# A change to a kernel

A Trainium2 kernel in raw Bass. Each change is traced through the code before it is run; then its result is given, and at the end why.

## The inputs

From the reference program:

~~~python
D_MODEL = 1024
BATCH = 1
SEQ = 512
DEPTH = 1
DEC_BATCH = 8
DEC_SEQ = 8
PAST_LEN = 4096
PAGE_SIZE = 128
ATT_HEADS = 4
ATT_HEAD_DIM = 64
ATT_V_DIM = 2 * ATT_HEAD_DIM
ATT_WIDTH = ATT_HEADS * ATT_V_DIM
SSD_HEADS = 8
SSD_HEAD_DIM = 64
SSD_WIDTH = SSD_HEADS * SSD_HEAD_DIM
SSD_GROUPS = 2
D_STATE = 128
CONV_W = 4
CONV_DIM = SSD_WIDTH + 2 * SSD_GROUPS * D_STATE
SSD_CHUNK = 128
MIX_WIDTH = ATT_WIDTH + SSD_WIDTH
IN_WIDTH = 3 * ATT_WIDTH + SSD_WIDTH + CONV_DIM + SSD_HEADS
SPLITS = [ATT_WIDTH, 2 * ATT_WIDTH, 3 * ATT_WIDTH, 3 * ATT_WIDTH + SSD_WIDTH,
          3 * ATT_WIDTH + SSD_WIDTH + CONV_DIM]
D_FF = 4 * D_MODEL
N_BUCKETS = 32
MAX_DISTANCE = 128
MAX_EXACT = N_BUCKETS // 2
Q_BLOCK = 128
EPS = 1e-6
kernel_name = "hymba_diffattn_ssd_decoder_step"
F32 = jnp.float32
~~~

The reference program's inputs, by name, type and shape:

~~~text
x_prompt: float32 [1, 512, 1024]
x_sample: float32 [8, 8, 1024]
cache_k: float32 [1, 320, 128, 4, 2, 64]
cache_v: float32 [1, 320, 128, 4, 128]
state_conv: float32 [1, 8, 3, 1024]
state_ssm: float32 [1, 8, 8, 64, 128]
page_table: int32 [8, 32]
c_prompt: float32 [1, 1024]
c_sample: float32 [8, 1024]
rel_bias: float32 [32, 4]
w_ada: float32 [1, 1024, 6144]
b_ada: float32 [1, 6144]
g_mix: float32 [1, 1024]
g_ffn: float32 [1, 1024]
w_in: float32 [1, 1024, 3080]
w_out: float32 [1, 1024, 1024]
lam_q1: float32 [1, 64]
lam_k1: float32 [1, 64]
lam_q2: float32 [1, 64]
lam_k2: float32 [1, 64]
subln_g: float32 [1, 128]
conv_w: float32 [1, 4, 1024]
conv_b: float32 [1, 1024]
dt_bias: float32 [1, 8]
a_log: float32 [1, 8]
d_skip: float32 [1, 8]
ssd_norm_g: float32 [1, 512]
w_up: float32 [1, 1024, 4096]
w_down: float32 [1, 4096, 1024]
g_final: float32 [1024]
~~~

## The kernel

This version passes the check below. Parts that the changes do not touch are left out, as marked.

~~~python
from contextlib import ExitStack
import concourse.bass as bass
from concourse import mybir
F32 = mybir.dt.float32
F32R = mybir.dt.float32r
I32 = mybir.dt.int32
ALU = mybir.AluOpType
ACT = mybir.ActivationFunctionType
AX = mybir.AxisListType.X
P = 128
D = 1024
KT = D // P
TP, NB, DT = 512, 8, 8
TS = NB * DT
T = TP + TS
HF = T // 2
MT = TP // P
PAGES, PAGE = 32, 128
H, HD, VD = 4, 64, 128
SH, SP_, NS, GR = 8, 64, 128, 2
CONV = SH * SP_ + 2 * GR * NS
XT_, BT_ = 4, 4
NF = 4 * D // P
TAB = 384
OFF = 127
BIG = -1.0e30
EPS = 1e-6
IT = 256
IP = 4
SLOTS = 4
SLOT = KT * IT
XPW = 3 + TP + NB * (DT + 3)
C_BADA, C_GMIX, C_GFFN, C_GFIN, C_CB, C_CW, C_SSD, C_SUB = 0, 48, 56, 64, 72, 80, 112, 116
NROW = 117
K_ID, K_ONE, K_NM, K_NMS, K_BLK = 0, P, 2 * P, 3 * P, 3 * P + TS
K_SUM = K_BLK + NB
K_N = K_SUM + 9
NBIAS = DT + PAGE
class Tally:
    def __init__(self, sem):
        self.sem, self.n = sem, 0
    def up(self, ins):
        ins.then_inc(self.sem, 1)
        self.n = self.n + 1
def link(eng, ins, tally):
    tally.up(ins)
    eng.wait_ge(tally.sem, tally.n)
def program(nc, a, o, scratch):
    ctx = ExitStack()
    with ctx:
        def sb(name, shape):
            return ctx.enter_context(nc.sbuf_tensor(name, shape, F32))
        sems = {}
        def S(name):
            if name not in sems:
                sems[name] = ctx.enter_context(nc.semaphore(name))
            return sems[name]
        SETUP_ACT = {"silu_exp": 1, "alog_exp": 2, "lam_exp": 3}
        SETUP_DVE = {"silu_rows": 1, "ct_ready": 2, "lam_prod": 3, "lam_ready": 4, "tables_ready": 5, "prefix_ready": 6}
        SETUP_PS = {"ct_ps": 1, "cols_ps": 2, "lam_ps": 3, "tables_ps": 4, "cs_ps": 5}
        SSD_PS = {"tok_ps": 1, "dec_ps": 2, "final_ps": 3}
        def twin(name, shape):
            with ExitStack() as place:
                rounded = place.enter_context(nc.sbuf_tensor(name + "_r", shape, F32R))
            return sb(name, shape), rounded
# ... lines 66 to 76 left out
        small = sb("small", [P, 64])
# ... lines 78 to 82 left out
        def at(off, *shape, parts=P, of=arena):
            n = 1
            for s in shape:
                n *= s
            v = of[0:parts, off:off + n]
            if len(shape) == 2:
                v = v.rearrange("p (a b) -> p a b", b=shape[1])
            if len(shape) == 3:
                v = v.rearrange("p (a b c) -> p a b c", b=shape[1], c=shape[2])
            if len(shape) == 4:
                v = v.rearrange("p (a b c d) -> p a b c d", b=shape[1], c=shape[2], d=shape[3])
            return v
        def at_r(off, *shape):
            return at(off, *shape, of=arena_r)
        kT = at(0, H, T)
# ... lines 98 to 102 left out
        qT = at(13272, H, TP)
        TMP = 15320
# ... lines 105 to 114 left out
        wrev = at(TMP, H, 2 * P)
        wb = at(TMP + 1024, H, 2 * P)
# ... lines 117 to 137 left out
        NK = PAGES * PAGE
        DEC = 8448
# ... lines 140 to 148 left out
        UH = NF // 2
# ... lines 150 to 160 left out
        ident = cst[:, K_ID:K_ID + P]
        ones = cst[:, K_ONE:K_ONE + P]
        bk = [ctx.enter_context(nc.psum_tensor(f"bank{i}", [P, 512], F32)) for i in range(8)]
        def norm_banks(k):
            return (bk[0], bk[1]) if k == 2 else (bk[6], bk[7])
        def ffn_banks(ph, c, t):
            b = 4 * ph if c is None else 4 * ((c + 1 + ph) % 2)
            return bk[b + 2 * t], bk[b + 2 * t + 1]
        n_in = 12
        N_ADA1, N_ADA2 = 8, 16
        I_IN = N_ADA1
        I_ADA2 = I_IN + n_in
        I_DEC = I_ADA2 + N_ADA2
        BODY = ["K0", "K1", "V0", "K2", "V1", "K3", "V2", "K4", "V3", "K5", "V4", "K6", "V5", "V6", "K7", "V7"]
        STEPS = ["T0", "T1", "S0", "P0", "V0", "P1", "S1", "T2", "V1", "P2", "S2", "T3", "V2", "P3", "S3", "T4", "V3",
                 "P4", "S4", "T5", "V4", "P5", "S5", "T6", "V5", "P6", "S6", "V6", "P7", "P8", "T7", "V7", "S7"]
        I_LOOP = I_DEC + 8
        I_LAST = I_LOOP + 16 * (NB - 1)
        I_OUT = I_LAST + 8
        I_UP = I_OUT + 4
        N_FFN = 32
        ring_sem = [S(f"ring_loaded{k}") for k in range(SLOTS)]
        def landed(n):
            def upto(lo, hi, inc):
                hi = min(hi, n + 1)
                return sum(inc for m in range(lo, hi) if m % SLOTS == n % SLOTS) if hi > lo else 0
            return upto(0, I_DEC, 16) + upto(I_DEC, I_OUT, 16 * IP) + upto(I_OUT, I_UP + N_FFN + SLOTS, 16)
        def slot_r(n):
            return ring_r[:, (n % SLOTS) * SLOT:(n % SLOTS + 1) * SLOT]
        def slot(n):
            return ring[:, (n % SLOTS) * SLOT:(n % SLOTS + 1) * SLOT]
        def split(n):
            return n - I_IN if n < I_OUT else n_in + n - I_OUT
        def high(n):
            return wh_in[n % 2] if n < I_OUT else wh_ffn[:, n % 2, :]
        def split_high(act, n, i=0, step=0):
            arrived(act, n, i, step)
            if n >= I_OUT + 2 or I_IN + 2 <= n < I_OUT:
                act.wait_ge(S("ring_used"), i * step + (n - 1))
            nc.scalar.activation(high(n), slot(n), ACT.Copy).then_inc(S("w_high"), 1)
        def split_low(v, n, i=0, step=0):
            v.wait_ge(S("w_high"), i * step + (split(n) + 1))
            nc.vector.tensor_tensor(slot_r(n), slot(n), high(n), ALU.subtract).then_inc(S("w_low"), 1)
        def parts(pe, n, i=0, step=0):
            pe.wait_ge(S("w_low"), i * step + (split(n) + 1))
            return [w.rearrange("p (k c) -> p k c", k=KT) for w in (high(n), slot_r(n))]
        def arrived(eng, n, i=0, step=0):
            per = landed(n + step) - landed(n) if step else 0
            eng.wait_ge(ring_sem[n % SLOTS], i * per + landed(n) if step else landed(n))
        def rows4(dram, r0, nk, c0, nc_):
            return dram[r0:r0 + nk * P, c0:c0 + nc_].rearrange("(k p) c -> p k c", p=P)
        def seg(v, s):
            return v[:, s:s + TP], v[:, 3 + TP:XPW].rearrange("p (b w) -> p b w", w=DT + 3)[:, :, s:s + DT]
# ... lines 214 to 216 left out
        def _(sp):
            def free(n, i=None, step=0):
                if i is not None:
                    sp.wait_ge(S("ring_used"), i * step + (n - SLOTS + 1))
                elif n >= SLOTS:
                    sp.wait_ge(S("ring_used"), n - SLOTS + 1)
            def load(n, src, nk=KT, i=None, step=0):
                free(n, i, step)
                sp.dma_start(slot(n).rearrange("p (k c) -> p k c", k=nk), src).then_inc(ring_sem[n % SLOTS], 16)
            for dst, src in ((crow[0:1, :], a["c_prompt"]), (crow[1:9, :], a["c_sample"]), (cst[:, :], a["shape_consts"])):
                sp.dma_start(dst, src).then_inc(S("cond_loaded"), 16)
# ... lines 228 to 259 left out
            f0 = bass.AP(scratch.tensor, scratch.offset, [[1, P], [TAB, H], [1, 2 * P]])
            sp.dma_start(wrev, f0).then_inc(S("bias_loaded"), 16)
            sp.wait_ge(S("near_zero"), 1)
            for h in range(H):
# ... lines 264 to 333 left out
        def _(pool):
# ... lines 335 to 341 left out
            for m in range(5):
                pool.wait_ge(S("kout_ready"), m + 1)
                n = P if m < MT else TS
                dst = o["k_p"][m * P:(m + 1) * P, :] if m < MT else o["k_s"]
# ... lines 346 to 380 left out
        def _(pe):
            mm, tr = pe.matmul, pe.transpose
            def turn_x(k, m, src, banks):
                n = P if m < MT else TS
                for half in range(2):
                    if m >= len(banks) // 2 or k:
                        pe.wait_ge(S("xt_a" if half == 0 else "xt_v"), 5 * k + m - len(banks) // 2 + 1)
                    for f in range(4):
                        ins = tr(banks[(2 * m + half) % len(banks)][:, f * P:f * P + n],
                                 src[0:n, half, f * P:(f + 1) * P], ident[0:n, 0:n])
                    ins.then_inc(S("xt_ps"), 1)
            def norm_sum(k):
                for f in range(KT):
                    pe.wait_ge(S("squares"), KT * k + f + 1)
                    x = hT if k == 0 else sq
                    b0, b1 = norm_banks(k)
                    mm(b0[:, 0:HF], ones, x[:, f, 0:HF], start=(f == 0), stop=(f == KT - 1))
                    ins = mm(b1[:, 0:HF], ones, x[:, f, HF:T], start=(f == 0), stop=(f == KT - 1))
                ins.then_inc(S("ssum"), 1)
            def ada_parts(bank, j, w):
                w = w.rearrange("p (k c) -> p k c", k=KT)
                for f in range(KT):
                    r = 32 * (f % 4)
                    ins = mm(bank[r:r + 9, (j % 2) * IT:(j % 2 + 1) * IT], cT[:, f, :], w[:, f, :],
                             start=(f < 4), stop=(f >= 4))
                ins.then_inc(S("ring_used"), 1)
# ... lines 407 to 427 left out
            pe.wait_ge(S("params_loaded"), 16 * N_PAR)
            tr(bk[6][:, 0:NROW], vrow[0:NROW, :], ident[0:NROW, 0:NROW]).then_inc(S("setup_ps"), 1)
            pe.wait_ge(S("setup_dve"), SETUP_DVE["lam_prod"])
            mm(bk[6][:, 0:2], ones[0:HD, :], small[0:HD, 12:14], start=True, stop=True)
# ... lines 432 to 451 left out
            norm_sum(0)
            def dense(bp, bs, w, c0, m, fs, hi, lo, start=True, stop=True):
                for j, f in enumerate(fs):
                    for k, (a_, b_) in enumerate(((w[0], hi), (w[0], lo), (w[1], hi))):
                        s = start and j == 0 and k == 0
                        e = stop and j == len(fs) - 1 and k == 2
                        mm(bp[0:m, 0:HF], a_[:, j, c0:c0 + m], b_[:, f, 0:HF], start=s, stop=e)
                        ins = mm(bs[0:m, 0:HF], a_[:, j, c0:c0 + m], b_[:, f, HF:T], start=s, stop=e)
                return ins
            def dense_half(bank, half, w, c0, fs, hi, lo, start, stop):
                for j, f in enumerate(fs):
                    for k, (a_, b_) in enumerate(((w[0], hi), (w[0], lo), (w[1], hi))):
                        ins = mm(bank[:, 0:HF], a_[:, f, c0:c0 + P], b_[:, f, half * HF:(half + 1) * HF],
                                 start=start and j == 0 and k == 0, stop=stop and j == len(fs) - 1 and k == 2)
                return ins
            def tok_rows():
                pe.wait_ge(S("rows_ready"), 1)
                for m in range(5):
                    n = P if m < MT else TS
                    for r in range(3):
                        ins = tr(bk[6][0:n, (3 * m + r) * SH:(3 * m + r + 1) * SH], rows[0:SH, r, m * P:m * P + n],
                                 ident[0:SH, 0:SH])
                ins.then_inc(S("ssd_ps"), 1)
                for h in range(SH):
                    ins = mm(bk[7][:, h * 12:(h + 1) * 12], ident[0:SH, h:h + 1].to_broadcast([SH, P]),
                             small[0:SH, 24:36], start=True, stop=True)
                ins.then_inc(S("ssd_ps"), 1)
            def conv_ends():
                pe.wait_ge(S("ends_ready"), 8)
                for c in range(8):
                    ins = tr(bk[c // 4][0:27, (c % 4) * P:(c % 4 + 1) * P], gc[:, c, :], ident)
                ins.then_inc(S("conv_ps"), 1)
                pe.wait_ge(S("conv_rows"), 1)
# ... lines 485 to 517 left out
            for m in range(5):
                n = P if m < MT else TS
                if m >= 2:
                    pe.wait_ge(S("kout_ready"), m - 1)
                for h in range(H):
                    ins = tr(bk[m % 2][0:n, h * P:(h + 1) * P], kT[:, h, m * P:m * P + n], ident)
                ins.then_inc(S("kout_ps"), 1)
            units = [(h, qb) for h in range(H) for qb in range(MT)]
            def ada_item(x):
                if x >= 2 and x % 2 == 0:
                    pe.wait_ge(S("ada_sb"), 2 + N_ADA1 // 2 + x // 2)
                arrived(pe, I_ADA2 + x)
                ada_parts(bk[1], x, slot(I_ADA2 + x))
            def mod_tiles(k):
                if k == 0:
                    pe.wait_ge(S("ada_sb"), 2 + (N_ADA1 + N_ADA2) // 2)
                for t in range(4):
                    ins = mm(bk[1][:, (4 * k + t) * 9:(4 * k + t + 1) * 9], adas2[:, k, t * P:(t + 1) * P],
                             cst[:, K_SUM:K_SUM + 9], start=True, stop=True)
                if k == N_ADA2 // 2 - 1:
                    ins.then_inc(S("mod_ps"), 1)
            def att_scores(x):
                h, qb = units[x]
                nk = (qb + 1) * P
                if x >= 2:
                    pe.wait_ge(S("att_exp"), 2 * (x - 1))
                for j in range(2):
                    ins = mm(bk[2 + 2 * (x % 2) + j][:, 0:nk], qT[64 * j:64 * j + 64, h, qb * P:(qb + 1) * P],
                             kT[64 * j:64 * j + 64, h, 0:nk], start=True, stop=True)
                ins.then_inc(S("att_s"), 1)
            def att_transpose(x):
                h, qb = units[x]
                pe.wait_ge(S("att_p"), x + 1)
                if x >= 2:
                    pe.wait_ge(S("att_pt"), x - 1)
                for kb in range(qb + 1):
                    ins = tr(bk[6 + x % 2][:, kb * P:(kb + 1) * P], pj[:, x % 2, 0, kb * P:(kb + 1) * P], ident)
                ins.then_inc(S("att_t"), 1)
            def att_values(x):
                h, qb = units[x]
                pe.wait_ge(S("att_pt"), x + 1)
                if qb == 0 and h >= 1:
                    pe.wait_ge(S("att_o"), h)
                for kb in range(qb + 1):
                    ins = mm(bk[0][:, qb * P:(qb + 1) * P], vtk[:, kb, h * VD:(h + 1) * VD],
                             pts[:, x % 2, kb * P:(kb + 1) * P], start=(kb == 0), stop=(kb == qb))
                ins.then_inc(S("att_v"), 1)
            pe.wait_ge(S("kout_ready"), 5)
            pe.wait_ge(S("dec_sb"), 1)
            NU = len(units)
            att_scores(0)
            for x in range(NU + 2):
                if x + 1 < NU:
                    att_scores(x + 1)
                if x < NU:
                    ada_item(x)
                if 1 <= x <= NU:
                    att_transpose(x - 1)
                if x >= 2:
                    att_values(x - 2)
            def head_norm(bank, k, n):
                pe.wait_ge(S("att_sq"), k + 1)
                mm(bank[:, 0:n], ones, hT[:, k % H, 0:n], start=True, stop=True).then_inc(S("att_ss"), 1)
            for h in range(H):
                head_norm(bk[2 + h], h, TP)
# ... lines 583 to 615 left out
            def bcast(h):
                if h >= 2:
                    pe.wait_ge(S("cexp"), h - 1)
                sel = ident[0:SH, h:h + 1].to_broadcast([SH, P])
                mm(bk[h % 2][:, :], sel, rows[0:SH, 1, 0:TP], start=True, stop=True)
                mm(bk[2 + h % 2][:, 0:TS], sel, rows[0:SH, 1, TP:T], start=True, stop=True).then_inc(S("cs_bc"), 1)
            def ssd_y(h):
                t, r = h // 2, h % 2
# ... lines 624 to 666 left out
            for t in range(4):
                for q in range(2):
# ... lines 669 to 671 left out
                    mm(bk[4 + q][:, :], xws[:, t * P:(t + 1) * P],
                       bblk[0:TS, t // 2, 4 * q:4 * q + 4, :].rearrange("p b n -> p (b n)"),
                       start=True, stop=True).then_inc(S("ssm_ps"), 1)
            pe.wait_ge(S("dec_start"), 1)
            pe.wait_ge(S("dec_start_a"), 1)
            def turn_k(n, g, i=None, step=0):
                arrived(pe, n, i, step) if step else arrived(pe, n)
                src = slot(n).rearrange("p (q c) -> p q c", q=IP)
                items = g if i is None else i * 8 + (8 + g)
                for p in range(IP):
                    if i is not None or g or p >= 2:
                        pe.wait_ge(S("kt_sb"), items * IP + (p - 1))
                    for h in range(H):
                        ins = tr(bk[p % 2][:, h * P:(h + 1) * P], src[:, p, h * P:(h + 1) * P], ident)
                    ins.then_inc(S("kt_ps" if p < IP - 1 else "ring_used"), 1)
            def score(g, i=None):
                items = g if i is None else i * 8 + (8 + g)
                if g == 0:
                    pe.wait_ge(S("q_ready"), 1 if i is None else i + 2)
                if i is not None or g >= 2:
                    pe.wait_ge(S("s_sb"), items - 1)
                pe.wait_ge(S("kt_sb"), items * IP + IP)
                for h in range(H):
                    ins = mm(bk[2 + g % 2][32 * h:32 * h + 32, :], qcur[:, h, :], kts[:, g % 2, h, :],
                             start=True, stop=True)
                ins.then_inc(S("s_ps"), 1)
            def new_scores():
                for h in range(H):
                    ins = mm(bk[7][32 * h:32 * h + 32, 0:TS], qcur[:, h, :], kT[:, h, TP:T], start=True, stop=True)
                ins.then_inc(S("new_ps"), 1)
# ... lines 702 to 716 left out
            def turn_p(g, exps):
                if g % 2 == 0 and g < 8:
                    pe.wait_ge(S("exp_done"), exps + (g // 2 + 1))
                bank = bk[4 + 2 * (g % 2)]
                if g < 8:
                    for p in range(IP):
                        ins = tr(bank[:, p * P:(p + 1) * P], pr[:, (IP * g + p) * P:(IP * g + p + 1) * P], ident)
                else:
                    ins = tr(bank[0:TS, 0:P], pr[:, NK:NK + TS], ident)
                ins.then_inc(S("pt_ps"), 1)
            def combine(i, new):
                pe.wait_ge(S("on_ready"), i + 1)
                pe.wait_ge(S("new_sb"), new)
                mm(bk[7][:, P:P + NB * H], on, sel, start=True, stop=True).then_inc(S("od_ps"), 1)
            for g in range(8):
                turn_k(I_DEC + g, g)
# ... lines 733 to 764 left out
            pe.wait_ge(S("od_sq"), 1)
            mm(bk[4][:, 0:H * TS], ones, odt[:, 0, :], start=True, stop=True).then_inc(S("od_ss"), 1)
            w = parts(pe, I_OUT)
            for t in range(2):
# ... lines 769 to 784 left out
            for ph in range(2):
# ... lines 786 to 788 left out
                with pe.Fori(0, 2) as i:
                    for k in range(4):
                        w = parts(pe, up + k, i, 4)
                        for t in range(2):
                            x = 2 * k + t
                            pe.wait_ge(S("up_sb"), i * 8 + (UH * ph + x + 1))
                            bp, bs = ffn_banks(ph, None, x % 2)
                            if ph == 0 and x == 0:
# ... lines 797 to 831 left out
        def _(act):
            step = Tally(S("act_step"))
            act.preload_act_table_set("natural_log_exp_and_others")
            def A(out, in_, f, **kw):
                return act.activation(out, in_, f, **kw)
# ... lines 837 to 840 left out
            def take_x(k, m, bank):
                n = P if m < MT else TS
                act.wait_ge(S("xt_ps"), 10 * k + 2 * m + 1)
                A(xT[:, 0:4, m * P:m * P + n], bank[:, :].rearrange("p (k c) -> p k c", k=4)[:, :, 0:n],
                  ACT.Copy).then_inc(S("xt_a"), 1)
            act.wait_ge(S("setup_ps"), SETUP_PS["lam_ps"])
            A(small[:, 18:20], bk[6][:, 0:2], ACT.Exp).then_inc(S("setup_act"), 1)
# ... lines 848 to 851 left out
            def squares(k, f):
                A(hT[:, f, :] if k == 0 else sq[:, f, :], xT[:, f, :], ACT.Square).then_inc(S("squares"), 1)
            def rstd(k):
                act.wait_ge(S("ssum"), k + 1)
                b0, b1 = norm_banks(k)
                link(act, A(rs[:, 0:HF], b0[:, 0:HF], ACT.Ln, scale=1.0 / D, bias=cst_eps), step)
                link(act, A(rs[:, HF:T], b1[:, 0:HF], ACT.Ln, scale=1.0 / D, bias=cst_eps), step)
                A(rs[:, :], rs[:, :], ACT.Exp, scale=-0.5).then_inc(S("rstd"), 1)
            def modulate(k, g, sh, hh):
                for f in range(KT + 1):
                    if f < KT:
                        act.wait_ge(S("xn"), KT * k + f + 1)
                        A(hT[:, f, 0:TP], hT[:, f, 0:TP], ACT.Identity, scale=g[:, f, 0:1], bias=mod[:, sh + f, 0:1])\
                            .then_inc(S("h_prompt"), 1)
                    if f >= 1:
                        act.wait_ge(S("h_sample"), KT * k + f)
                        act.wait_ge(S("h_prompt"), KT * k + f)
                        A(hh[:, f - 1, :], hT[:, f - 1, :], ACT.Copy).then_inc(S("h_high"), 1)
            cst_eps = small[:, 63:64]
            act.wait_ge(S("eps_ready"), 1)
# ... lines 872 to 880 left out
            act.wait_ge(S("wdt_loaded"), 16)
            A(wdth, wdt, ACT.Copy).then_inc(S("wdt_high"), 1)
            def sigmoid(out, x, done):
                link(act, A(out, x, ACT.Exp, scale=-1.0), step)
                link(act, A(out, out, ACT.Ln, bias=1.0), step)
                A(out, out, ACT.Exp, scale=-1.0).then_inc(S(done), 1)
# ... lines 887 to 933 left out
            NU = 16
            for x in range(NU + 1):
# ... lines 936 to 939 left out
                if x < NU:
                    h, qb = x // MT, x % MT
                    nk = (qb + 1) * P
                    for j in range(2):
                        act.wait_ge(S("att_m"), 2 * x + j + 1)
                        if x >= 2 and j == 0:
                            act.wait_ge(S("att_t"), x - 1)
# ... lines 947 to 949 left out
                if x >= 1:
# ... lines 951 to 954 left out
                    nk = (y % MT + 1) * P
                    A(pts[:, y % 2, 0:nk], bk[6 + y % 2][:, 0:nk], ACT.Copy).then_inc(S("att_pt"), 1)
            act.wait_ge(S("att_o"), H)
            A(hT[:, H - 1, 0:TP], mix[:, H - 1, 0:TP], ACT.Square).then_inc(S("att_sq"), 1)
            def att_rstd(h):
                act.wait_ge(S("att_ss"), h + 1)
                link(act, A(hT[:, 4 + h, 0:TP], bk[2 + h][:, :], ACT.Ln, scale=1.0 / VD, bias=cst_eps), step)
                A(hT[:, 4 + h, 0:TP], hT[:, 4 + h, 0:TP], ACT.Exp, scale=-0.5).then_inc(S("att_r"), 1)
            att_rstd(0)
            att_rstd(1)
            for m in range(5):
                n = P if m < MT else TS
                act.wait_ge(S("btk_ps"), m + 1)
                if m == 0:
                    act.wait_ge(S("out_stored"), 16 * 7)
                A(btk[0:n, m, :], bk[6 + m % 2][0:n, 0:256], ACT.Copy).then_inc(S("btk_a"), 1)
            att_rstd(2)
            att_rstd(3)
            for g in range(GR):
                act.wait_ge(S("cb_ps"), g + 1)
                A(cbT[:, g, 0:TP], bk[4 + g][:, :], ACT.Copy).then_inc(S("cb_sb"), 1)
            act.wait_ge(S("cb_ps"), 3)
            A(cbT[0:TS, :, TP:T], bk[6][0:TS, 0:2 * TS].rearrange("p (g t) -> p g t", g=2), ACT.Copy)\
                .then_inc(S("cb_sb"), 1)
            act.wait_ge(S("att_n"), H)
            for b in range(NB):
                act.wait_ge(S("h0t_ps"), b + 1)
                A(h0T[:, b, :, :].rearrange("p t q -> p (t q)"), bk[b % 2][:, :], ACT.Copy).then_inc(S("h0t_sb"), 1)
            for h in range(SH):
                act.wait_ge(S("seg"), 5 * (h + 1))
# ... lines 985 to 1001 left out
            act.wait_ge(S("ssd_r"), 2)
            A(small[:, 56:57], cst_eps, ACT.Copy).then_inc(S("dec_start_a"), 1)
            def copy_page(page, i=None):
                if page % IP < IP - 1:
# ... lines 1006 to 1016 left out
            def softmax_exp(i, c):
                act.wait_ge(S("max_ready"), i + 1)
                lo, hi = c * (NK // 4), (c + 1) * (NK // 4) if c < 3 else NK + TS
                A(pr[:, lo:hi], sc[:, lo:hi], ACT.Exp, bias=small[:, 46:47], accum_out=small[:, 50 + c:51 + c])\
                    .then_inc(S("exp_done"), 1)
# ... lines 1022 to 1037 left out
                softmax_exp(NB - 1, c)
            act.wait_ge(S("od_ready"), 1)
            A(odt[:, 0, :].rearrange("p (h t) -> p h t", h=H), mix[:, 0:H, TP:T], ACT.Square).then_inc(S("od_sq"), 1)
            split_high(act, I_OUT)
            split_high(act, I_OUT + 1)
            act.wait_ge(S("od_ss"), 1)
            link(act, A(odt[:, 1, :], bk[4][:, 0:H * TS], ACT.Ln, scale=1.0 / VD, bias=cst_eps), step)
            A(odt[:, 1, :], odt[:, 1, :], ACT.Exp, scale=-0.5).then_inc(S("od_r"), 1)
            act.wait_ge(S("mix_ready"), 1)
            A(mh[:, 0:H, TP:T], mix[:, 0:H, TP:T], ACT.Copy).then_inc(S("m_high"), 1)
            for f in range(KT):
                act.wait_ge(S("op_sb"), f + 1)
                squares(1, f)
                if f % 2 == 1:
                    split_high(act, I_OUT + 2 + f // 2)
            rstd(1)
            modulate(1, g2, 24, hh_ffn)
            def up_tile(ph, x, i):
                n = I_UP + 16 * ph + x // 2
                if x % 2 == 0:
                    act.wait_ge(S("up_ps"), i * 4 + (8 * ph + x // 2 + 1))
                else:
                    act.wait_ge(S("ring_used"), i * 4 + (n + 1))
                tile = u[:, bass.ds(i * 8 + x, 1), :].rearrange("p a t -> p (a t)")
                htile = uh[:, bass.ds(i * 8 + x, 1), :].rearrange("p a t -> p (a t)")
                for half in range(2):
                    ins = A(tile[:, half * HF:(half + 1) * HF], ffn_banks(ph, None, x % 2)[half][:, 0:HF], ACT.Relu)
                    if half == 0:
                        ins.then_inc(S("relu_half"), 1)
                ins.then_inc(S("up_sb"), 1)
                act.wait_ge(S("relu_half"), i * 8 + (UH * ph + x + 1))
                act.wait_ge(S("up_sb"), i * 8 + (UH * ph + x + 3))
                A(htile, tile, ACT.Square).then_inc(S("u_high"), 1)
            for k in range(2):
                A(small[:, 56:57], cst_eps, ACT.Copy).then_inc(S("up_sb"), 1)
                act.wait_ge(S("up_sb"), k + 1)
            for ph in range(2):
                up, down = I_UP + 16 * ph, I_UP + 16 * ph + 8
                with act.Fori(0, 2) as i:
                    for k in range(4):
                        up_tile(ph, 2 * k, i)
                        up_tile(ph, 2 * k + 1, i)
                        split_high(act, up + k + 2, i, 4)
                if ph == 0:
                    with act.Fori(0, 2) as i:
                        for k in range(4):
                            split_high(act, down + k + 2, i, 4)
                else:
                    for k in range(6):
                        split_high(act, down + k + 2)
            for f in range(KT):
# ... lines 1089 to 1091 left out
            for m in range(5):
                n = P if m < MT else TS
                act.wait_ge(S("yt_ps"), 2 * m + 1)
                if m >= 2:
                    act.wait_ge(S(f"y_stored{m % 2}"), 16 * (m // 2))
                A(ytok[0:n, m % 2, 0:TP], bk[(2 * m) % 4][0:n, :], ACT.Copy).then_inc(S("yt_a"), 1)
        @block.vector
        def _(v):
            step = Tally(S("dve_step"))
            def L(ins):
                link(v, ins, step)
            def bc(ap, shape):
                return ap.to_broadcast(shape)
# ... lines 1105 to 1112 left out
            def take_x(k, m, bank):
                n = P if m < MT else TS
                v.wait_ge(S("xt_ps"), 10 * k + 2 * m + 2)
                v.tensor_copy(xT[:, 4:8, m * P:m * P + n], bank[:, :].rearrange("p (k c) -> p k c", k=4)[:, :, 0:n])\
                    .then_inc(S("xt_v"), 1)
            v.wait_ge(S("setup_ps"), SETUP_PS["ct_ps"])
            v.tensor_copy(cT[:, :, :], bk[5][:, 0:72].rearrange("p (k c) -> p k c", k=KT)).then_inc(S("setup_dve"), 1)
            def copy_ada(i):
                for q in range(2):
                    v.wait_ge(S("ring_used"), i * SLOTS + 2 * q + 2)
                    v.tensor_copy(adas[:, q, :], bk[4 + q][:, :]).then_inc(S("ada_sb"), 1)
# ... lines 1124 to 1134 left out
            L(v.tensor_tensor(small[:, 17:18], small[:, 19:20], small[:, 18:19], ALU.subtract))
            v.tensor_scalar(small[:, 17:18], small[:, 17:18], -0.2, None, ALU.add).then_inc(S("setup_dve"), 1)
            v.wait_ge(S("setup_dve"), SETUP_DVE["lam_ready"])
            v.wait_ge(S("setup_ps"), SETUP_PS["tables_ps"])
# ... lines 1139 to 1155 left out
            def modulate(k, g, sh, hh):
                v.wait_ge(S("rstd"), k + 1)
                for j in range(KT + 2):
                    if j < KT:
                        v.tensor_tensor(hT[:, j, :], xT[:, j, :], rs[:, :], ALU.mult).then_inc(S("xn"), 1)
                        hs = hT[:, j, TP:T].rearrange("p (b t) -> p b t", b=NB)
                        v.wait_ge(S("xn"), KT * k + j + 1)
                        mod_step.up(v.tensor_tensor(hs, hs, bc(g[:, j, 1:9].unsqueeze(2), [P, NB, DT]), ALU.mult))
                        v.wait_ge(mod_step.sem, KT * k + j + 1)
                        v.tensor_tensor(hs, hs, bc(mod[:, sh + j, 1:9].unsqueeze(2), [P, NB, DT]), ALU.add)\
                            .then_inc(S("h_sample"), 1)
                    if k == 0 and j == 2:
                        split_low(v, I_IN)
                    if j >= 2:
                        f = j - 2
                        v.wait_ge(S("h_high"), KT * k + f + 1)
                        v.tensor_tensor(hl[:, f, :], hT[:, f, :], hh[:, f, :], ALU.subtract).then_inc(S("h_low"), 1)
            def take_mod(bank, t0, nt):
                L(v.tensor_tensor(mod[:, t0:t0 + nt, :], bank[:, 0:nt * 9].rearrange("p (t c) -> p t c", c=9),
                                  bc(cols[:, C_BADA + t0:C_BADA + t0 + nt].unsqueeze(2), [P, nt, 9]), ALU.add))
            def gain(g, t0, c0):
                L(v.tensor_scalar(g[:, :, :], mod[:, t0:t0 + KT, :], 1.0, None, ALU.add))
                return v.tensor_tensor(g[:, :, :], g[:, :, :], bc(cols[:, c0:c0 + KT].unsqueeze(2), [P, KT, 9]),
                                       ALU.mult)
# ... lines 1180 to 1203 left out
            def conv_out(c):
                v.wait_ge(S("taps"), c + 1)
                v.wait_ge(S("ends_ready"), c + 1)
                v.wait_ge(S("conv_gate"), c + 1)
                v.tensor_tensor(xp[:, c, 0:T], cv[:, c % 2, :], ce[:, c % 2, :], ALU.mult).then_inc(S("xa_ready"), 1)
# ... lines 1209 to 1211 left out
            for n, (kind, t) in enumerate(tiles):
# ... lines 1213 to 1218 left out
                if n == 10:
                    v.wait_ge(S("ip_dve"), 9)
                    v.wait_ge(S("ip_act"), 9)
                    L(v.tensor_scalar(dt, raw, -1.0, None, ALU.mult))
                    v.tensor_tensor(dt, dt, raw, ALU.max).then_inc(S("dt_abs"), 1)
                if n == 11:
                    v.wait_ge(S("dt_ln"), 1)
# ... lines 1226 to 1270 left out
            v.wait_ge(S("ssd_ps"), SSD_PS["dec_ps"])
            v.tensor_copy(dec[:, :, :], bk[7][:, 0:96].rearrange("p (h c) -> p h c", h=SH)).then_inc(S("dec_sb"), 1)
            v.wait_ge(S("dec_sb"), 1)
            v.wait_ge(S("z_ready"), 4)
            v.wait_ge(S("conv_ps"), 1)
            v.wait_ge(S("tables_stored"), 16)
            L(v.tensor_copy(sout[0:27, 0:512], bk[0][0:27, :]))
            v.tensor_copy(sout[0:27, 512:1024], bk[1][0:27, :]).then_inc(S("conv_rows"), 1)
            for m in range(5):
                n = P if m < MT else TS
                v.wait_ge(S("kout_ps"), m + 1)
                if m >= 2:
                    v.wait_ge(S(f"kout_stored{m % 2}"), 16 * (m // 2))
                v.tensor_copy(kout[0:n, m % 2, :], bk[m % 2][0:n, :]).then_inc(S("kout_ready"), 1)
            v.wait_ge(S("bias_loaded"), 16 * (1 + 2 * H))
            L(v.tensor_copy(wb, wrev[:, :, ::-1]))
            L(v.tensor_copy(nearb[:, 0:DT], nearr[:, 0:DT][:, ::-1]))
            L(v.tensor_copy(nearb[:, DT:NBIAS], nearr[:, DT:NBIAS][:, ::-1]))
            L(v.tensor_tensor(newb.rearrange("p b (c k) -> p (b c) k", c=NB), newb.rearrange("p b (c k) -> p (b c) k", c=NB),
                              bc(nearb[:, 0:DT].unsqueeze(1), [P, NB * NB, DT]), ALU.add))
            NU = 16
            def att_max(x):
                h, qb = x // MT, x % MT
                nk = (qb + 1) * P
                nb_ = min(2 * P, nk)
                v.wait_ge(S("att_s"), x + 1)
                for j in range(2):
                    s = bk[2 + 2 * (x % 2) + j]
                    near = s[:, nk - nb_:nk]
                    step.up(v.tensor_tensor(near, near, wb[:, h, 2 * P - nb_:2 * P], ALU.add))
                v.wait_ge(step.sem, step.n)
                for j in range(2):
                    s = bk[2 + 2 * (x % 2) + j]
                    m_ = small[:, 36 + 2 * (x % 2) + j:37 + 2 * (x % 2) + j]
                    L(v.tensor_reduce(m_, s[:, 0:nk], AX, ALU.max))
                    v.tensor_scalar(m_, m_, -1.0, None, ALU.mult).then_inc(S("att_m"), 1)
            def att_combine(x):
                nk = (x % MT + 1) * P
                v.wait_ge(S("att_exp"), 2 * x + 2)
                r = small[:, 44 + 2 * (x % 2):46 + 2 * (x % 2)]
                L(v.reciprocal(r, small[:, 40 + 2 * (x % 2):42 + 2 * (x % 2)]))
                L(v.tensor_tensor(r[:, 1:2], r[:, 1:2], small[:, 17:18], ALU.mult))
                p0, p1 = pj[:, x % 2, 0, 0:nk], pj[:, x % 2, 1, 0:nk]
                L(v.tensor_scalar(p0, p0, r[:, 0:1], None, ALU.mult))
                v.scalar_tensor_tensor(p0, p1, r[:, 1:2], p0, ALU.mult, ALU.add).then_inc(S("att_p"), 1)
            def att_out(h):
                v.wait_ge(S("att_v"), MT * (h + 1))
                v.tensor_copy(mix[:, h, 0:TP], bk[0][:, :]).then_inc(S("att_o"), 1)
            for x in range(NU + 3):
                if x >= 6 and (x - 6) % 4 == 0:
                    att_out((x - 6) // 4)
# ... lines 1322 to 1364 left out
            for h in range(SH + 2):
                if h < SH:
# ... lines 1367 to 1373 left out
                    v.scalar_tensor_tensor(lg[0:TS, h % 3, TP:T], bk[2 + h % 2][0:TS, 0:TS], tok[0:TS, MT, 1, h:h + 1],
                                           cst[0:TS, K_NMS:K_NMS + TS], ALU.subtract, ALU.add).then_inc(S("seg"), 1)
                if 1 <= h <= SH:
                    k, g = h - 1, (h - 1) // 4
# ... lines 1378 to 1383 left out
                if h >= 2 and h % 2 == 1:
# ... lines 1385 to 1389 left out
                    v.scalar_tensor_tensor(mix[:, 4 + t, TP:T], xp[:, t, TP:T], skip, bk[6 + t % 2][:, 0:TS],
                                           ALU.mult, ALU.add).then_inc(S("y_sb"), 1)
                    v.wait_ge(S("y_sb"), t + 1)
                    v.tensor_tensor(mix[:, 4 + t, :], mix[:, 4 + t, :], zT[:, t, :], ALU.mult)\
                        .then_inc(S("y_gated"), 1)
            v.wait_ge(S("y_gated"), 4)
            v.wait_ge(step.sem, step.n)
            for g in range(GR):
                ins = v.tensor_tensor(bblk[0:TS, g, :, :], bc(btk[0:TS, MT, g * NS:(g + 1) * NS].unsqueeze(1), [TS, NB, NS]),
# ... lines 1399 to 1405 left out
            for t in range(4):
                for q in range(2):
# ... lines 1408 to 1414 left out
                    ins.then_inc(S("ssm_sb"), 1)
            v.wait_ge(step.sem, step.n)
            v.wait_ge(S("ssm_sb"), 8)
            v.memset(small[:, 61:62], 0.0).then_inc(S("ssm_ready"), 1)
# ... lines 1419 to 1425 left out
            v.memset(small[:, 61:62], 0.0).then_inc(S("dec_start"), 1)
            chain = Tally(S("dec_step"))
            def take_scores(g, n):
                v.wait_ge(S("s_ps"), n + (g + 1))
                bank, dst = bk[2 + g % 2], sc[:, g * 512:(g + 1) * 512]
                if g < 7:
                    chain.up(v.tensor_reduce(small[:, 36 + g:37 + g], bank[:, :], AX, ALU.max))
                    v.tensor_copy(dst, bank[:, :]).then_inc(S("s_sb"), 1)
                else:
                    chain.up(v.tensor_tensor(dst[:, 384:512], bank[:, 384:512], nearb[:, DT:NBIAS], ALU.add))
                    v.tensor_copy(dst[:, 0:384], bank[:, 0:384]).then_inc(S("s_sb"), 1)
                    v.wait_ge(S("s_sb"), n + 8)
                    v.wait_ge(chain.sem, chain.n)
                    link(v, v.tensor_reduce(small[:, 43:44], dst, AX, ALU.max), chain)
            def take_new(b, n):
                v.wait_ge(S("new_ps"), n + 1)
                link(v, v.tensor_tensor(sc[:, NK:NK + TS], bk[7][:, 0:TS],
                                        newb[:, bass.ds(b, 1), :].rearrange("p a c -> p (a c)"), ALU.add), chain)
                v.tensor_reduce(small[:, 44:45], sc[:, NK:NK + TS], AX, ALU.max).then_inc(S("new_sb"), 1)
            def largest(b):
                v.wait_ge(S("new_sb"), b + 1)
                link(v, v.tensor_reduce(small[:, 45:46], small[:, 36:45], AX, ALU.max), chain)
                v.tensor_scalar(small[:, 46:47], small[:, 45:46], -1.0, None, ALU.mult).then_inc(S("max_ready"), 1)
            def copy_p(groups, g):
                v.wait_ge(S("pt_ps"), groups + (g + 1))
                bank = bk[4 + 2 * (g % 2)]
                if g < 8:
                    ins = v.tensor_copy(pT[:, g % 2, :], bank[:, :])
                else:
                    ins = v.tensor_copy(pT[0:TS, 0, 0:P], bank[0:TS, 0:P])
                ins.then_inc(S("pt_sb"), 1)
            def inverse(i):
                v.wait_ge(S("exp_done"), i * 4 + 4)
                link(v, v.tensor_reduce(small[:, 54:55], small[:, 50:54], AX, ALU.add), chain)
                link(v, v.reciprocal(small[:, 55:56], small[:, 54:55]), chain)
            def finish(i):
                v.wait_ge(S("o_ps"), i + 1)
                v.tensor_scalar(on, bk[5][:, 0:P], small[:, 55:56], None, ALU.mult).then_inc(S("on_ready"), 1)
            def take_out(i):
                v.wait_ge(S("od_ps"), i + 1)
                v.tensor_copy(mix[:, 0:H, bass.ds(TP + i * DT, DT)],
                              bk[7][:, P:P + NB * H].rearrange("p (h t) -> p h t", h=H)).then_inc(S("od_sb"), 1)
            for g in range(8):
                v.wait_ge(S("m_high"), g + 1)
                end = TP if g < H else T
                step.up(v.tensor_tensor(ml[:, g, 0:end], mix[:, g, 0:end], mh[:, g, 0:end], ALU.subtract))
                if g >= 1:
                    take_scores(g - 1, 0)
                if g == 4:
                    take_new(0, 0)
                if g >= 3:
                    if g == 3:
                        v.wait_ge(S("ssm_stored"), 16 * NB)
                    take_x(1, g - 3, bk[6])
            take_scores(7, 0)
            largest(0)
            v.memset(small[:, 61:62], 0.0).then_inc(S("od_sb"), 1)
            v.wait_ge(S("od_sb"), 1)
            base = chain.n
            per = 9 + 1 + 1 + 2
            with v.Fori(0, NB - 1) as i:
                chain.n = i * per + base
                for what in STEPS:
                    kind, g = what[0], int(what[1:])
                    if what == "S0":
                        inverse(i)
                    if kind == "S":
                        take_scores(g, i * 8 + 8)
                    if kind == "P":
                        copy_p(i * 9, g)
                    if what == "S3":
                        take_new(i + 1, i + 1)
                    if what == "V7":
                        finish(i)
                largest(i + 1)
                take_out(i)
            chain.n = base + per * (NB - 1)
            inverse(NB - 1)
            for g in range(9):
# ... lines 1505 to 1524 left out
            for x in range(KT):
# ... lines 1526 to 1536 left out
                L(v.tensor_tensor(g8, bs[:, TP - HF:HF].rearrange("p (b t) -> p b t", b=NB),
                                  bc(ga[:, 1:9].unsqueeze(2), [P, NB, DT]), ALU.mult))
                v.tensor_tensor(xs, xs, g8, ALU.add).then_inc(S("op_sb"), 1)
                v.wait_ge(S("op_sb"), x + 1)
                if x % 2 == 1:
# ... lines 1542 to 1548 left out
            def up_low(ph, x, i):
                v.wait_ge(S("u_high"), i * 8 + (UH * ph + x + 1))
                tile = u[:, bass.ds(i * 8 + x, 1), :].rearrange("p a t -> p (a t)")
                htile = uh[:, bass.ds(i * 8 + x, 1), :].rearrange("p a t -> p (a t)")
                ltile = ul[:, bass.ds(i * 8 + x, 1), :].rearrange("p a t -> p (a t)")
                square.n = i * 8 + (UH * ph + x)
                link(v, v.tensor_tensor(tile, tile, tile, ALU.mult), square)
                v.tensor_tensor(ltile, tile, htile, ALU.subtract).then_inc(S("u_ready"), 1)
            def down_tiles(ph, c, i):
                down = I_UP + 16 * ph + 8
                for t in range(2):
# ... lines 1560 to 1574 left out
                    xs = tile[:, TP:T].rearrange("p (b t) -> p b t", b=NB)
                    v.tensor_tensor(xs, xs, g8, ALU.add).then_inc(S("down_sb"), 1)
            for ph in range(2):
                up, down = I_UP + 16 * ph, I_UP + 16 * ph + 8
# ... lines 1579 to 1608 left out
N_PAR = 22
N_POOL = 320
# ... lines 1611 to 1645 left out
_OUTS = [("y_p", (TP, D)), ("y_s", (TS, D)), ("k_p", (TP, 512)), ("v_p", (TP, 512)), ("conv_p", (3, CONV)),
         ("ssm_p", (512, NS)), ("k_s", (TS, 512)), ("v_s", (TS, 512)), ("conv_s", (NB * 3, CONV)),
         ("ssm_s", (NB * 512, NS))]
_SHAPES = [(1, TP, D), (NB, DT, D), (1, 1, TP, H, 2, HD), (1, 1, TP, H, VD), (1, 1, 3, CONV), (1, 1, SH, SP_, NS),
           (1, NB, DT, H, 2, HD), (1, NB, DT, H, VD), (1, NB, 3, CONV), (1, NB, SH, SP_, NS)]
def kernel(**inputs):
# ... lines 1652 to 1660 left out
    a = {k[3:]: nc.dram_tensor(k, v.shape, mybir.dt.from_np(v.dtype), kind="ExternalInput").ap()
         for k, v in arrays.items()}
    o = {k: nc.dram_tensor(f"out_{k}", s, F32, kind="ExternalOutput").ap() for k, s in _OUTS}
    scratch = nc.dram_tensor("bias_tables", (2, H, TAB), F32, kind="Internal").ap()
# ... lines 1665 to 1668 left out
~~~

## The check

Each version is built for the chip and then run in the instruction-level simulator with its race detector on. The run must end, and the outputs must be finite and agree with the reference within bounds. A version can fail by a data race, a semaphore race, a deadlock, NaN or inf, wrong values, a read of memory that it has not written, or a refusal by the build. The simulator fills memory that was never written with NaN and refuses most reads of bytes that still belong to an earlier tile.

## Change 1, to the kernel above

~~~diff
--- before.py
+++ after.py
@@ -539,11 +539,15 @@
             def att_scores(x):
                 h, qb = units[x]
                 nk = (qb + 1) * P
+                near = min(2 * P, nk)
                 if x >= 2:
                     pe.wait_ge(S("att_exp"), 2 * (x - 1))
                 for j in range(2):
-                    ins = mm(bk[2 + 2 * (x % 2) + j][:, 0:nk], qT[64 * j:64 * j + 64, h, qb * P:(qb + 1) * P],
-                             kT[64 * j:64 * j + 64, h, 0:nk], start=True, stop=True)
+                    mm(bk[2 + 2 * (x % 2) + j][:, 0:nk], qT[64 * j:64 * j + 64, h, qb * P:(qb + 1) * P],
+                       kT[64 * j:64 * j + 64, h, 0:nk], start=True, stop=False)
+                for j in range(2):
+                    ins = mm(bk[2 + 2 * (x % 2) + j][:, nk - near:nk], ident, wb[:, h, 2 * P - near:2 * P],
+                             start=False, stop=True)
                 ins.then_inc(S("att_s"), 1)
             def att_transpose(x):
                 h, qb = units[x]
@@ -562,7 +566,7 @@
                     ins = mm(bk[0][:, qb * P:(qb + 1) * P], vtk[:, kb, h * VD:(h + 1) * VD],
                              pts[:, x % 2, kb * P:(kb + 1) * P], start=(kb == 0), stop=(kb == qb))
                 ins.then_inc(S("att_v"), 1)
-            pe.wait_ge(S("kout_ready"), 5)
+            pe.wait_ge(S("kout_ready"), 6)
             pe.wait_ge(S("dec_sb"), 1)
             NU = len(units)
             att_scores(0)
@@ -1050,6 +1054,9 @@
                 squares(1, f)
                 if f % 2 == 1:
                     split_high(act, I_OUT + 2 + f // 2)
+            for k in range(2):
+                A(small[:, 56:57], cst_eps, ACT.Copy).then_inc(S("up_sb"), 1)
+                act.wait_ge(S("up_sb"), k + 1)
             rstd(1)
             modulate(1, g2, 24, hh_ffn)
             def up_tile(ph, x, i):
@@ -1068,9 +1075,6 @@
                 act.wait_ge(S("relu_half"), i * 8 + (UH * ph + x + 1))
                 act.wait_ge(S("up_sb"), i * 8 + (UH * ph + x + 3))
                 A(htile, tile, ACT.Square).then_inc(S("u_high"), 1)
-            for k in range(2):
-                A(small[:, 56:57], cst_eps, ACT.Copy).then_inc(S("up_sb"), 1)
-                act.wait_ge(S("up_sb"), k + 1)
             for ph in range(2):
                 up, down = I_UP + 16 * ph, I_UP + 16 * ph + 8
                 with act.Fori(0, 2) as i:
@@ -1283,7 +1287,7 @@
                     v.wait_ge(S(f"kout_stored{m % 2}"), 16 * (m // 2))
                 v.tensor_copy(kout[0:n, m % 2, :], bk[m % 2][0:n, :]).then_inc(S("kout_ready"), 1)
             v.wait_ge(S("bias_loaded"), 16 * (1 + 2 * H))
-            L(v.tensor_copy(wb, wrev[:, :, ::-1]))
+            v.tensor_copy(wb, wrev[:, :, ::-1]).then_inc(S("kout_ready"), 1)
             L(v.tensor_copy(nearb[:, 0:DT], nearr[:, 0:DT][:, ::-1]))
             L(v.tensor_copy(nearb[:, DT:NBIAS], nearr[:, DT:NBIAS][:, ::-1]))
             L(v.tensor_tensor(newb.rearrange("p b (c k) -> p (b c) k", c=NB), newb.rearrange("p b (c k) -> p (b c) k", c=NB),
@@ -1292,18 +1296,11 @@
             def att_max(x):
                 h, qb = x // MT, x % MT
                 nk = (qb + 1) * P
-                nb_ = min(2 * P, nk)
                 v.wait_ge(S("att_s"), x + 1)
                 for j in range(2):
                     s = bk[2 + 2 * (x % 2) + j]
-                    near = s[:, nk - nb_:nk]
-                    step.up(v.tensor_tensor(near, near, wb[:, h, 2 * P - nb_:2 * P], ALU.add))
-                v.wait_ge(step.sem, step.n)
-                for j in range(2):
-                    s = bk[2 + 2 * (x % 2) + j]
                     m_ = small[:, 36 + 2 * (x % 2) + j:37 + 2 * (x % 2) + j]
-                    L(v.tensor_reduce(m_, s[:, 0:nk], AX, ALU.max))
-                    v.tensor_scalar(m_, m_, -1.0, None, ALU.mult).then_inc(S("att_m"), 1)
+                    v.tensor_reduce(m_, s[:, 0:nk], AX, ALU.max, negate=True).then_inc(S("att_m"), 1)
             def att_combine(x):
                 nk = (x % MT + 1) * P
                 v.wait_ge(S("att_exp"), 2 * x + 2)
@@ -1444,8 +1441,7 @@
                 v.tensor_reduce(small[:, 44:45], sc[:, NK:NK + TS], AX, ALU.max).then_inc(S("new_sb"), 1)
             def largest(b):
                 v.wait_ge(S("new_sb"), b + 1)
-                link(v, v.tensor_reduce(small[:, 45:46], small[:, 36:45], AX, ALU.max), chain)
-                v.tensor_scalar(small[:, 46:47], small[:, 45:46], -1.0, None, ALU.mult).then_inc(S("max_ready"), 1)
+                v.tensor_reduce(small[:, 46:47], small[:, 36:45], AX, ALU.max, negate=True).then_inc(S("max_ready"), 1)
             def copy_p(groups, g):
                 v.wait_ge(S("pt_ps"), groups + (g + 1))
                 bank = bk[4 + 2 * (g % 2)]
@@ -1482,7 +1478,7 @@
             v.memset(small[:, 61:62], 0.0).then_inc(S("od_sb"), 1)
             v.wait_ge(S("od_sb"), 1)
             base = chain.n
-            per = 9 + 1 + 1 + 2
+            per = 9 + 1 + 2
             with v.Fori(0, NB - 1) as i:
                 chain.n = i * per + base
                 for what in STEPS:
~~~

### Trace

1. The diff, in its order.
 - `att_scores`: the score matmuls get `stop=False`, and two identity matmuls add `wb` into the near columns of `bk[2..5]`.
 - PE waits for `kout_ready` 6 instead of 5.
 - ACT's two dummy `up_sb` increments move ahead of `rstd(1)`. They write `small[:, 56:57]`.
 - The `wb` copy increments `kout_ready` instead of going through `L`.
 - `att_max` loses the PSUM add, its waits and the multiply by -1, and uses `negate=True`.
 - `largest` becomes one negated reduce into `small[:, 46:47]`; `per` goes from 13 to 12.

2. Value of the new sum. The moving operand is `wb[:, h, 2P-near:2P]`, the stationary one `ident`, so the product is `wb` itself. For qb=0, nk=128 and near=128: columns 0:128 receive `wb[.., 128:256]`. For qb=1 the columns are 0:256, for qb=3 they are 256:512 with `wb[.., 0:256]`. The old `near` slice had the same indices. Masks come from `BIG = -1.0e30`, which is finite, so zero times a mask entry in the contraction stays zero. All 128 partitions of `wrev` are loaded: the largest table index is 127+255=382, below TAB=384. The result is the old result up to fp32 rounding.

3. Do the written bits make the second matmul add? The first matmul of bank 2+2(x%2)+j has `start=True` over 0:nk, which clears that bank and sets the bits of every column that the second one covers. The j=1 start clears only its own bank, so j=0's bits survive. The Trainium skill's PSUM page says a matmul without the first flag adds where the bit is set and that the last flag has no effect. Columns 0:nk-near for qb=2 and 3 get no `stop=True`; by that statement they still hold a readable value. Whether a builder check objects is not shown.

4. Operand legality. `wb` and `ident` are fp32 SBUF over 128 partitions, N is at most 256, output in one bank. The j=1 score uses rows 64..127 and the identity matmul all rows, into the same bank. Could they collide as row tiles? The identity matmul shares the array rows of its predecessor, and the tensor engine page states that matmuls start and complete in program order. These are not disjoint row tiles running side by side.

5. Who writes `wb` before PE reads it? Only DVE's `v.tensor_copy(wb, wrev[:, :, ::-1])`, the sixth `kout_ready` increment after five in the `for m in range(5)` loop. PE's `wait_ge(S("kout_ready"), 6)` precedes `att_scores(0)`. Other printed waiters use values up to 5 in the pool loop and up to 3 on PE; DVE is a strict FIFO, so count 5 still means the five kout copies. No printed wait becomes ambiguous.

6. Does the new PE wait close a cycle? DVE reaches the sixth increment after `kout_ps` 5, issued by PE before the wait, and after `bias_loaded` 16*9. PE formerly could run `att_scores(0)`, `att_scores(1)` and `ada_item(0)` before needing DVE. A cycle would need the bias DMAs to sit behind ring load 24, which waits for `ring_used` 21, the increment of `ada_item(0)`. The printed `sp` code issues the `wrev` DMA near its start, followed by `near_zero` and the loop over H. Some lines around it are left out, but nothing printed puts load 24 ahead of it.

7. Is `wb` or `wrev` memory reused too soon? Every later access ordered behind `att_m` or `att_s` sits behind the PE reads, because DVE waits `att_s` x+1, raised by the last identity matmul. Dropping `L` on the copy leaves no DVE reader of `wb` in the printed code. The next `L` on `nearb` waits for a later instruction of the same FIFO.

8. `att_max` without its waits. DVE waits for `att_s` x+1 and reduces each bank straight into `m_`, with no second DVE reader. ACT waits for `att_m` 2x+j+1. At x=2 `small[:, 36:38]` is rewritten; `att_s` 3 required `att_exp` 2, which means both exps of x=0 are done. At x=15, `att_exp` 28 covers x=13. While ACT reads the j=0 bank, DVE reads the j=1 bank, which is separate. Do the lost waits uncover `r` in `att_combine`? Slot x%2 returns two units later, with three `L` waits of the unit between them. Covered.

9. `negate=True` has to negate the maximum. A negated result equals the old pair; the Trainium skill does not say how the keyword behaves, and it reads as an ordinary reduce option. It is used the same way in both places.

10. `largest`. The reads are 36:45. Column 43 and, by FIFO, 36..42 are covered by the link in `take_scores(7)`; column 44 by `new_sb` b+1. The removed link also kept the next write of column 36 behind this read. Is that still ordered? The next `take_scores(0)` follows `inverse(i)`, which waits `exp_done` i*4+4. ACT raises that only after `max_ready` i+1, the reduce's own increment. For i=0 this is `exp_done` 4 after `max_ready` 1; for i=6, 28 after 7. Overwriting column 46 in `largest(i+1)` also follows `exp_done` i*4+4. Ordered.

11. Chain counts. `take_scores` gives 7+2=9, `take_new` 1, `inverse` 2, `largest` 0: 12 per trip, equal to `9 + 1 + 2`. Base is 9+1=10, taken from `chain.n` itself. The first trip starts at 10, trip 3 at 46, the last trip (i=6) at 82, and after the loop 10+84=94. Exact.

12. The `up_sb` move. Totals stay 2 plus one per tile, so ACT's x+3 waits are unchanged. The counts 1 and 2 that PE waits for are now reached before `modulate(1)`. What did they guard? Tiles x=0 and 1 of ph=0 use `bk[0..3]`; ACT's `rstd(1)` reads `bk[6]` and `bk[7]`. Earlier output-projection reads end before `op_sb` 8, which ACT awaits before the last square, and that square feeds PE's second norm sum. Operand readiness for h lies in the `ph == 0 and x == 0` branch, whose body is left out; a special branch for the first tile fits per-f waits on `h_low`, which itself follows `h_high`. If it waited on nothing, PE would read h too early; the printed lines do not show that. The dummy write to column 56 is self-waited twice and nothing printed reads it.

13. Forecast. The counts, banks and buffers close. The riskiest new access is PE's read of `wb`, closed by the sixth `kout_ready`. The left-out h waits, SP order and the unstopped columns keep some doubt. The version is expected to pass.

Verdict before the run: it passes the check (chance of passing: 84 in 100).

### Result

The version passed the check.

## Why change 1 passed

A near version deadlocked:

~~~text
DeadlockException: Deadlock detected!
simulate(): machine quiescent with 41 timeline(s) still parked — deadlock:
  core 0 I-10436: parked on SemWait { wait: SyncWait { sync_type: semaphore, id: 244, ant_name: Some("dec_step"), wait_mode: sem_ge_reg, wait_value: None, wait_reg: Some("DVE_tmp_10433") }, receive_overhead_ns: 7 }
  core 0 I-11516: parked on SemWait { wait: SyncWait { sync_type: semaphore, id: 107, ant_name: Some("ring_used"), wait_mode: sem_ge_reg, wait_value: None, wait_reg: Some("SP_tmp_1094") }, receive_overhead_ns: 0 }
[cut]
~~~

From that version to this one:

~~~diff
--- before.py
+++ after.py
@@ -1479,5 +1479,5 @@
             v.wait_ge(S("od_sb"), 1)
             base = chain.n
-            per = 9 + 1 + 1 + 2
+            per = 9 + 1 + 2
             with v.Fori(0, NB - 1) as i:
                 chain.n = i * per + base
~~~

The easiest place to break is the hand-kept count of `dec_step`. Inside `v.Fori(0, NB - 1)` each trip resets `chain.n = i * per + base`, so `per` must equal the increments that one trip makes. The new `largest` raises only `max_ready`, because its former `link(..., chain)` is gone. A trip now gives 9 from `take_scores` (seven, plus two at g=7), 1 from `take_new` and 2 from `inverse`, so 12, which is what `per = 9 + 1 + 2` says. `base` is read from `chain.n` and is 10.

The near version differs only in `per = 9 + 1 + 1 + 2`, which is 13. Trip 0 ends at 22, but trip 1 starts its count at 23. The first link of `inverse(1)` then waits for 24 while the semaphore stands at 23. The message shows a register-valued wait on `dec_step` with `DVE_tmp_10433`. It prints no value, so `inverse(1)` is the likely place. The parked SP wait on `ring_used` is likely a consequence.

The rule comes from the code: a computed wait value must match the increments actually made. The column reuse formerly ordered by that link is closed by `inverse(i)`, which waits `exp_done` i*4+4, behind `max_ready` i+1.

The trace in hindsight. The forecast was right. Step 11 decided it: 12 per trip, base 10, trips starting at 10, 46 and 82, and 94 after the loop, all of which recount correctly. Step 10 closes the ordering that the removed link had given. 

Step 6 rested partly on left-out SP lines, step 12 on the unseen body of `if ph == 0 and x == 0`, and step 9 on a reading of `negate=True`. The pass settles these for the simulator and the check. It also settles step 3's doubt whether the builder objects to columns without `stop=True`. It does not settle them for a chip, which was not run.

To carry over. When a change drops or adds a counted increment in a helper called inside a `Fori` loop, recount the per-trip constant that computes the wait values, and compare the first wait of the second trip with what the semaphore can reach. Also check what the removed wait had ordered.
